# A change to a kernel

A Trainium2 kernel in Tile. Each change is traced through the code before it is run; then its result is given, and at the end why.

## The inputs

From the reference program:

~~~python
D_MODEL = 1024
BATCH = 1
SEQ = 1024
DEPTH = 1
CHUNK = 64
HEAD_DIM = 64
N_HEADS_A = 8
N_HEADS_B = 8
WIDTH_A = N_HEADS_A * HEAD_DIM
WIDTH_B = N_HEADS_B * HEAD_DIM
LEFT_CHUNKS = 8
BAND = (LEFT_CHUNKS + 1) * CHUNK
REL_CLIP = 256
N_REL = 2 * REL_CLIP + 1
SB_BLOCK = 128
D_FF = -(-8 * D_MODEL // (3 * 256)) * 256
IN_COLS = 3 * WIDTH_A + 3 * WIDTH_B + 2 * D_MODEL
DEEPNORM_ALPHA = (2 * DEPTH) ** 0.25
DEEPNORM_BETA = (8 * DEPTH) ** -0.25
LN_EPS = 1e-5
kernel_name = "hybrid_chunk_relbias_stickbreaking_deepnorm"
_drawn_inputs = setup_inputs
def setup_inputs(seed: int = 0) -> dict:
    key = jax.random.key(seed)
    ks = jax.random.split(key, 16)
    D = D_MODEL
    x = jax.random.normal(ks[0], (BATCH, SEQ, D), jnp.float32)
    w_in = jax.random.normal(ks[1], (DEPTH, D, IN_COLS), jnp.float32) * D ** -0.5
    col_scale = jnp.concatenate([
        jnp.ones((2 * WIDTH_A,)), jnp.full((WIDTH_A,), DEEPNORM_BETA),
        jnp.ones((2 * WIDTH_B,)), jnp.full((WIDTH_B,), DEEPNORM_BETA),
        jnp.ones((2 * D,))]).astype(jnp.float32)
    w_in = w_in * col_scale
    b_gate = 0.01 * jax.random.normal(ks[2], (DEPTH, 2 * D), jnp.float32)
    rel_bias = 0.1 * jax.random.normal(ks[3], (DEPTH, N_HEADS_A, N_REL), jnp.float32)
    w_proj_a = jax.random.normal(ks[4], (DEPTH, WIDTH_A, D), jnp.float32) * WIDTH_A ** -0.5
    w_proj_b = jax.random.normal(ks[5], (DEPTH, WIDTH_B, D), jnp.float32) * WIDTH_B ** -0.5
    w_out = jax.random.normal(ks[6], (DEPTH, D, D), jnp.float32) * (D ** -0.5 * DEEPNORM_BETA)
    ln1_g = 1.0 + 0.02 * jax.random.normal(ks[7], (DEPTH, D), jnp.float32)
    ln1_b = 0.02 * jax.random.normal(ks[8], (DEPTH, D), jnp.float32)
    w_ffn_in = jax.random.normal(ks[9], (DEPTH, D, 2 * D_FF), jnp.float32) * D ** -0.5
    w_ffn_out = jax.random.normal(ks[10], (DEPTH, D_FF, D), jnp.float32) * (D_FF ** -0.5 * DEEPNORM_BETA)
    ln2_g = 1.0 + 0.02 * jax.random.normal(ks[11], (DEPTH, D), jnp.float32)
    ln2_b = 0.02 * jax.random.normal(ks[12], (DEPTH, D), jnp.float32)
    return {"x": x, "w_in": w_in, "b_gate": b_gate, "rel_bias": rel_bias,
            "w_proj_a": w_proj_a, "w_proj_b": w_proj_b, "w_out": w_out,
            "ln1_g": ln1_g, "ln1_b": ln1_b, "w_ffn_in": w_ffn_in,
            "w_ffn_out": w_ffn_out, "ln2_g": ln2_g, "ln2_b": ln2_b}
def setup_inputs(seed=0):
    import zlib
    import numpy as np
    out = dict(_drawn_inputs(seed))
    spreads = {}
    factors = {'b_gate': 64.0,
     'rel_bias': 8.0,
     'w_proj_a': 3.309,
     'ln1_g': 2.749,
     'ln1_b': 2.86,
     'ln2_g': 7.991,
     'ln2_b': 8.159}
    for name, (base, spread) in spreads.items():
        noise = np.random.default_rng([zlib.crc32(name.encode()), seed]).standard_normal(out[name].shape)
        drawn = base * np.exp(spread * noise) if base else spread * noise
        out[name] = __import__('jax').numpy.asarray(drawn.astype(out[name].dtype))
    for name, factor in factors.items():
        out[name] = (out[name] * factor).astype(out[name].dtype)
    return out
~~~

## The kernel

This version passes the check below.

~~~python
from contextlib import ExitStack
import numpy as np
import concourse.bacc as _bacc
import concourse.bass as bass
import concourse.tile as tile
from concourse import bass_utils, mybir
from concourse.masks import make_identity
from concourse._compat import with_exitstack
F32 = mybir.dt.float32
F32R = mybir.dt.float32r
AF = mybir.ActivationFunctionType
ALU = mybir.AluOpType
PSUM = bass.MemoryType.PSUM
DRAM = bass.MemoryType.DRAM
P = 128
S = 1024
D = 1024
KT = D // P
DH = 64
N_PAIR = 4
N_REL = 513
D_FF = 2816
NF = D_FF // P
ALPHA = 2.0 ** 0.25
EPS = 1e-5
BIG = 1e30
HW = 512
LO, HI = slice(0, HW), slice(HW, 2 * HW)
LAG = 2
LEAD = ((6, 7, 9, 9, 10, 10, 11, 11, 12, 12, 13, 13), (7, 8, 9, 9, 10, 10, 11, 11, 12, 12, 13, 14))
FILL = (18.0, 42.0)
SLOTS = dict(bw=9, pt=4, yt=3, qs=2, kh=2, kl=2, v=2, gt=3, kp=4, op=8, xt=16)
BANKS = dict(mm=2, sc=2, tr=3, pv=1)
@with_exitstack
def hybrid_trunk_kernel(ctx: ExitStack, tc, x, xt, w_in, b_gate, rel_bias, w_proj,
                        w_out, ln1_g, ln1_b, w_ffn_in, w_ffn_out, ln2_g, ln2_b, out):
    nc = tc.nc
    cst = ctx.enter_context(tc.tile_pool(name="cst", bufs=1))
    sml = ctx.enter_context(tc.tile_pool(name="sml", bufs=4))
    ps = ctx.enter_context(tc.tile_pool(name="ps", bufs=1, space=PSUM))
    dr = ctx.enter_context(tc.tile_pool(name="dr", bufs=1, space=DRAM))
    pool = ctx.enter_context(tc.tile_pool(name="slots", bufs=1))
    def slot(tag, name, dtype=F32):
        return pool.tile([P, 1024], dtype, tag=tag, name=name, bufs=SLOTS[tag])
    turn_of = {}
    def cycle(tags, name, dtype=F32):
        turn_of[tags] = turn_of.get(tags, -1) + 1
        return slot(tags[turn_of[tags] % len(tags)], name, dtype)
    QKV = ("qs", "kh", "kl", "v")
    def bank(tag, name):
        return ps.tile([P, HW], F32, tag=tag, name=name, bufs=BANKS[tag])
    def dram(name, n):
        return [dr.tile([P, 1024], F32, name=f"{name}{i}") for i in range(n)]
    mm = nc.tensor.matmul
    tr = nc.tensor.transpose
    dma = nc.sync.dma_start
    ident = cst.tile([P, P], F32, name="ident")
    make_identity(nc, ident)
    neghalf = cst.tile([P, 1], F32, name="neghalf")
    nc.gpsimd.memset(neghalf, -0.5)
    bg = cst.tile([P, 16], F32, name="bg")
    q_dr = [dr.tile([2 * P, S], F32, name=f"q_dr{i}") for i in range(8)]
    k_dr = [dr.tile([2 * P, S], F32, name=f"k_dr{i}") for i in range(8)]
    v_dr = dram("v_dr", 16)
    y_dr = dram("y_dr", 8)
    g_dr = dram("g_dr", 16)
    m_dr = dram("m_dr", 8)
    x1_dr = dram("x1_dr", 8)
    h_dr = dram("h_dr", NF)
    SEVEN = [(f0, f0 + 2) for f0 in (2, 6, 10, 14)]
    ORDER = (1, 2, 6, 5, 7, 3, 4)
    s_dr = [[dram(f"s_dr{g}_{hf}_", 7) for hf in range(2)] for g in range(4)]
    rel_dr = dr.tile([8, 896], F32, name="rel_dr")
    def split(dst_h, dst_l, src):
        nc.scalar.copy(dst_h, src)
        nc.vector.tensor_tensor(dst_l, src, dst_h.bitcast(F32), ALU.subtract)
    def mm3(acc, pairs):
        n = len(pairs)
        i = 0
        for lh, ll, rh, rl in pairs:
            mm(acc, lh, rh, start=(i == 0), stop=False)
            mm(acc, lh, rl, start=False, stop=False)
            i += 1
            mm(acc, ll, rh, start=False, stop=(i == n))
    def prep_left(W, nm, src, tag="op"):
        L = W["L"] = slot("gt", f"wL{nm}")
        dma(L, src)
        W["hl"] = split_w(L, f"wl{nm}", tag)
    def split_w(raw, nm, tag):
        h = slot(tag, f"{nm}h", F32R)
        l = slot(tag, f"{nm}l", F32R)
        split(h, l, raw)
        return h, l
    def prep_right(W, nm, src, tag, tag_a=None):
        sub = ALU.subtract
        L = W["L"]
        R = W["R"] = slot("gt", f"wR{nm}")
        dma(R, src)
        ta = slot("kp", f"ta{nm}")
        tb = slot("kp", f"tb{nm}")
        nc.vector.tensor_tensor(ta[:, LO], R[:, LO], L[:, LO], sub)
        nc.vector.tensor_tensor(tb[:, LO], R[:, HI], ta[:, LO], sub)
        nc.vector.tensor_tensor(tb[:, HI], L[:, HI], tb[:, LO], sub)
        W["hb"] = split_w(tb, f"wb{nm}", tag)
        nc.vector.tensor_tensor(ta[:, HI], R[:, HI], R[:, LO], sub)
        W["ha"] = split_w(ta, f"wa{nm}", tag_a or tag)
    def prep_last(W, nm, tag):
        c = slot(tag, f"wc{nm}", F32R)
        split(c[:, LO], c[:, HI], W["R"][:, HI])
        W["c"] = c
    def product(acc, W, ops, p, first):
        if p == 3:
            wh, wl = W["c"][:, LO], W["c"][:, HI]
        else:
            key, half = {1: ("hl", LO), 2: ("hl", HI), 5: ("ha", LO), 7: ("ha", HI),
                         6: ("hb", LO), 4: ("hb", HI)}[p]
            wh, wl = W[key][0][:, half], W[key][1][:, half]
        for kt in range(4):
            ks = slice(kt * P, (kt + 1) * P)
            rh, rl = ops[p][kt]
            for i, (lw, rx) in enumerate(((wh, rh), (wh, rl), (wl, rh))):
                mm(acc, lw[:, ks], rx, start=(first and kt == i == 0),
                   stop=(kt == 3 and i == 2), skip_group_check=not first)
    def pair_steps(nm, W, ops, c, done, xtag="mm"):
        st = {}
        def begin(key, tag, p):
            st[key] = bank(tag, f"{key}{nm}")
            product(st[key], W, ops, p, True)
        def add(dst, src):
            nc.vector.tensor_tensor(dst, src, dst, ALU.add)
        def p1():
            begin("sx", xtag, 1)
            nc.scalar.copy(c("11"), st["sx"])
        def p2():
            begin("sy", "sc", 2)
            add(c("11"), st["sy"])
            done("11", None)
        def p6():
            product(st["sx"], W, ops, 6, False)
            nc.scalar.copy(c("12"), st["sx"])
        def p5():
            begin("sz", "sc", 5)
            nc.scalar.copy(c("22"), st["sz"])
        def p7():
            product(st["sx"], W, ops, 7, False)
            add(c("22"), st["sx"])
            done("22", None)
        def p3():
            product(st["sz"], W, ops, 3, False)
            add(c("12"), st["sz"])
            done("12", None)
        def p4():
            product(st["sx"], W, ops, 4, False)
            done("21", st["sx"])
        return [p1, p2, p6, p5, p7, p3, p4]
    work = []
    for br in range(2):
        for i in range(4):
            work.append(("qk", br * 4 + i, br * 12 + i, br * 12 + 4 + i))
            if i % 2:
                work.append(("v", br * 4 + i - 1, br * 12 + 8 + i - 1, br * 12 + 8 + i))
    N_GATE = 5
    work += [("g", j, 24 + j, 32 + j) for j in range(N_GATE)]
    Wa = [dict() for _ in work]
    def left(i):
        prep_left(Wa[i], f"p{i}", w_in[work[i][2]])
    def right(i):
        prep_right(Wa[i], f"p{i}", w_in[work[i][3]], "op")
        prep_last(Wa[i], f"p{i}", "kp")
    sops = {}
    s_tags = iter(["bw"] * 9 + ["pt"] * 4 + ["yt"] * 3)
    for kt in range(4):
        for nm in ("s24", "s13"):
            sops[nm, kt] = tuple(slot(next(s_tags), f"{nm}{p}{kt}", F32R) for p in "hl")
    order_k = [0, 4, 1, 5, 2, 6, 3, 7]
    xraw = [None] * KT
    for k in order_k:
        xraw[k] = cycle(QKV, f"xraw{k}")
    left(0)
    for k in order_k:
        dma(xraw[k][:, LO], xt[k * P:(k + 1) * P, LO])
    xh = [slot("xt", f"xh{k}", F32R) for k in range(KT)]
    xl = [slot("xt", f"xl{k}", F32R) for k in range(KT)]
    for k in order_k:
        split(xh[k][:, LO], xl[k][:, LO], xraw[k][:, LO])
    R0 = slot("gt", "wRp0")
    dma(R0, w_in[work[0][3]])
    Wa[0]["hr"] = split_w(R0, "wrp0", "op")
    for k in order_k[:2]:
        dma(xraw[k][:, HI], xt[k * P:(k + 1) * P, HI])
    left(1)
    for k in order_k[2:]:
        dma(xraw[k][:, HI], xt[k * P:(k + 1) * P, HI])
    for k in order_k:
        split(xh[k][:, HI], xl[k][:, HI], xraw[k][:, HI])
    for kt in range(4):
        a, b = xraw[kt], xraw[kt + 4]
        s13 = slot("kp", f"s13_{kt}")
        s24 = slot("kp", f"s24_{kt}")
        nc.vector.tensor_tensor(s13[:, LO], a[:, HI], b[:, HI], ALU.add)
        nc.vector.tensor_tensor(s24[:, LO], s13[:, LO], a[:, LO], ALU.subtract)
        nc.vector.tensor_tensor(s24[:, HI], b[:, LO], s24[:, LO], ALU.subtract)
        nc.vector.tensor_tensor(s13[:, HI], a[:, LO], a[:, HI], ALU.subtract)
        for src, nm in ((s24, "s24"), (s13, "s13")):
            split(*sops[nm, kt], src)
    def s_op(nm, half):
        return [tuple(t[:, half] for t in sops[nm, kt]) for kt in range(4)]
    ops_x = {1: [(xh[k][:, LO], xl[k][:, LO]) for k in range(4)],
             2: [(xh[k][:, LO], xl[k][:, LO]) for k in range(4, 8)],
             4: [(xh[k][:, HI], xl[k][:, HI]) for k in range(4, 8)],
             5: s_op("s13", LO), 7: s_op("s13", HI), 6: s_op("s24", LO), 3: s_op("s24", HI)}
    def small_inputs():
        rel_sb = cycle(QKV, "rel_sb")[0:8, 0:896]
        rel_in = cycle(QKV, "rel_in")[0:8, 0:N_REL]
        dma(rel_in, rel_bias)
        nc.vector.tensor_copy(rel_sb[:, 383:896], rel_in[:, ::-1])
        nc.vector.tensor_copy(rel_sb[:, 0:383], rel_in[:, 512:513].to_broadcast([8, 383]))
        dma(rel_dr, rel_sb)
        dma(bg, b_gate)
    def store_hl(d, hi, lo):
        for h in range(2):
            rows = slice(h * DH, (h + 1) * DH)
            dma(d[h * P:h * P + DH], hi[rows].bitcast(F32))
            dma(d[h * P + DH:(h + 1) * P], lo[rows])
    def project_plain(i):
        W, pair = Wa[i], work[i][1]
        accs = {}
        for half in (LO, HI):
            for side, key in enumerate(("hl", "hr")):
                tag = "pv" if side and half == HI else "tr"
                acc = accs[side, half.start] = bank(tag, f"plain{side}_{half.start}")
                wh, wl = W[key]
                mm3(acc, [(wh[:, k * P:(k + 1) * P], wl[:, k * P:(k + 1) * P],
                           xh[k][:, half], xl[k][:, half]) for k in (0, 4, 1, 5, 2, 6, 3, 7)])
        def take():
            for side, (scale, d) in enumerate(((-0.125, q_dr), (1.0, k_dr))):
                h = cycle(QKV, f"hi{side}_{i}", F32R)
                t = cycle(QKV, f"lo{side}_{i}")
                for half in (LO, HI):
                    acc = accs[side, half.start]
                    nc.scalar.activation(h[:, half], acc, AF.Copy, scale=scale)
                    nc.vector.scalar_tensor_tensor(t[:, half], acc, scale,
                                                   h[:, half].bitcast(F32),
                                                   ALU.mult, ALU.subtract)
                store_hl(d[pair], h, t)
        return take
    def project(i):
        kind, pair = work[i][:2]
        tl = {}
        def tile_of(side):
            if side not in tl:
                tl[side] = cycle(QKV, f"c{side}_{i}")
            return tl[side]
        def c(name):
            return tile_of(name[1])[:, (LO, HI)[int(name[0]) - 1]]
        def out_qk(side):
            scale = (-0.125 if pair < 4 else 0.125) if side == "1" else 1.0
            t = tl[side]
            h = cycle(QKV, f"hi{side}_{i}", F32R)
            nc.scalar.activation(h, t, AF.Copy, scale=scale)
            nc.vector.scalar_tensor_tensor(t, t, scale, h.bitcast(F32), ALU.mult, ALU.subtract)
            d = (q_dr, k_dr)[side == "2"]
            store_hl(d[pair], h, t)
        def out_v(side):
            pr = pair + int(side) - 1
            vs = [cycle(QKV, f"v{pr}_{h}", F32R).rearrange("p (t c) -> p t c", t=8)
                  for h in range(2)]
            for hf in range(2):
                tp = bank("tr", f"vtp{pr}_{hf}")
                for j in range(4):
                    o = hf * HW + j * P
                    tr(tp[:, j * P:(j + 1) * P], tl[side][:, o:o + P], ident)
                t3 = tp.rearrange("p (t c) -> p t c", t=4)
                ts_ = slice(4 * hf, 4 * hf + 4)
                for h in range(2):
                    split(vs[h][:, ts_, 0:DH], vs[h][:, ts_, DH:P],
                          t3[:, :, h * DH:(h + 1) * DH])
            for h in range(2):
                dma(v_dr[2 * pr + h].rearrange("p (t c) -> p t c", t=8), vs[h].bitcast(F32))
        def out_g(side):
            dma(g_dr[2 * pair + int(side) - 1], tl[side])
        out = dict(qk=out_qk, v=out_v, g=out_g)[kind]
        def done(name, acc):
            if name == "21":
                nc.scalar.copy(c("21"), acc)
                out("1")
            elif name == "12":
                out("2")
        return pair_steps(f"p{i}", Wa[i], ops_x, c, done)
    def run_pairs(steps, left, right, also=lambda i: None, first=2, aside=lambda i: None,
                  then=lambda: None):
        n = len(steps)
        for j in range(first):
            steps[j][0]()
            steps[j][1]()
        then()
        for i in range(n):
            rest = steps[i][2:] if i < first else steps[i]
            for j, p in enumerate(rest):
                p()
                if j == 0 and i + 1 < n:
                    right(i + 1)
                if j == 1 and i + 2 < n:
                    left(i + 2)
                aside(i)
            also(i)
    def load_w(srcs, name, raw, hl, lo_eng):
        r = raw(f"wr_{name}")
        hi = hl(f"wh_{name}", F32R)
        lo = hl(f"wl_{name}", F32R)
        srcs = srcs if isinstance(srcs, list) else [(slice(0, 1024), srcs)]
        for cs, src in srcs:
            dma(r[:, cs], src)
        nc.scalar.copy(hi, r)
        lo_eng.tensor_tensor(lo, r, hi.bitcast(F32), ALU.subtract)
        return hi, lo
    def of(tag):
        return lambda name, dtype=F32: slot(tag, name, dtype)
    def load_gate(i, lo_eng):
        return load_w(w_in[24 + (i % 2) * 8 + i // 2], f"g{i}", of("op"), of("op"), lo_eng)
    def gate(i, w):
        gt = slot("gt", f"gate{i}")
        for hf, cs in enumerate((LO, HI)):
            acc = bank("mm", f"gps{i}_{hf}")
            for k in range(KT):
                ks = slice(k * P, (k + 1) * P)
                for j, (lw, rx) in enumerate(((w[0], xh), (w[0], xl), (w[1], xh))):
                    mm(acc, lw[:, ks], rx[k][:, cs], start=(k == j == 0),
                       stop=(k == KT - 1 and j == 2))
                    yield 1.0
            nc.scalar.copy(gt[:, cs], acc)
        dma(g_dr[i], gt)
    left(2)
    take = project_plain(0)
    right(1)
    take()
    run_pairs([project(i) for i in range(1, len(work))], lambda i: left(i + 1) if i > 1 else None,
              lambda i: right(i + 1), lambda i: small_inputs() if i == 2 else None)
    first_gate = 2 * N_GATE
    first_w = load_gate(first_gate, nc.vector)
    def load_qk(hd):
        i, h = hd["i"], hd["h"]
        n = 2 * i + h
        q, k = (d[i][h * P:(h + 1) * P] for d in (q_dr, k_dr))
        for key, part in (("qs", None), ("kh", 0), ("kl", DH)):
            t = hd[key] = slot(key, f"{key}{n}", F32R)
            if part is None:
                dma(t.bitcast(F32), q)
            else:
                for half in (slice(0, DH), slice(DH, P)):
                    dma(t[half].bitcast(F32), k[part:part + DH])
        if hd["br"] == 0:
            hd["bias"] = rel_bias_tile(hd["n"])
    def load_v(hd):
        n = 2 * hd["i"] + hd["h"]
        t = slot("v", f"v{n}", F32R)
        dma(t.bitcast(F32), v_dr[n])
        hd["v"] = t.rearrange("p (t c) -> p t c", t=8)
    def scores(name, hd, b, c0, n):
        q = hd["qs"][:, b * P:(b + 1) * P]
        ksl = slice(b * P + c0, b * P + c0 + n)
        sc = bank("sc", name)
        mm(sc[:, 0:n], q, hd["kh"][:, ksl], start=True, stop=False)
        mm(sc[:, 0:n], q, hd["kl"][:, ksl], start=False, stop=True)
        return sc
    def weight_tiles(nm, g):
        if g == 0:
            return [slot("bw", f"w_{nm}_{i}") for i in range(4)]
        t = [slot("bw", f"w_{nm}_{i}") for i in range(2)]
        return [t[0][:, 0:512], t[0][:, 512:896], t[1][:, 0:256], t[1][:, 256:384]]
    def rel_bias_tile(head):
        braw = slot("kp", f"braw{head}")
        src = rel_dr[head:head + 1, 0:640]
        dma(braw[:, 0:640],
            bass.AP(tensor=src.tensor, offset=src.offset, ap=[[1, P], [1, 640]]))
        bias = slot("kp", f"bias{head}")
        nc.scalar.activation(bias[:, 0:640], braw[:, 0:640][:, ::-1], AF.Copy, scale=-1.0)
        nc.gpsimd.memset(bias[0:DH, 576:640], BIG)
        nc.gpsimd.memset(bias[DH:P, 0:DH], BIG)
        return bias
    def soft_block(hd, b, s):
        nm = f"a{hd['n']}_{b}"
        bias = hd["bias"]
        w = min(5, 8 - b) * P
        st = sml.tile([P, 4], F32, name=f"st_{nm}", tag="st", bufs=8)
        cuts = [(0, 320), (320, 320)] if w == 640 else [(0, w)]
        for i, (c0, n) in enumerate(cuts):
            sc = scores(f"sc_{nm}_{i}", hd, b, c0, n)
            nc.vector.tensor_tensor_reduce(
                out=s[:, c0:c0 + n], in0=sc[:, 0:n], in1=bias[:, c0:c0 + n],
                op0=ALU.add, op1=ALU.min, scale=1.0,
                scalar=(3.0e38 if i == 0 else st[:, 0:1]), accum_out=st[:, i:i + 1])
        m = len(cuts) - 1
        nc.scalar.activation(s[:, 0:w], s[:, 0:w], AF.Exp, bias=st[:, m:m + 1],
                             scale=-1.0, accum_out=st[:, 2:3])
        nc.vector.reciprocal(st[:, 3:4], st[:, 2:3])
        nc.gpsimd.tensor_scalar(s[:, 0:w], s[:, 0:w], st[:, 3:4], 0.0, ALU.mult, ALU.add)
    aside = []
    def ident_ps():
        if not aside:
            aside.append(bank("tr", "ident_ps"))
            nc.vector.memset(aside[0], 0.0)
            nc.vector.tensor_copy(aside[0][:, 0:P], ident)
        return aside[0]
    def stick_block(hd, b, be):
        nm = f"b{hd['n']}_{b}"
        w = (8 - b) * P
        kp = slot("kp", f"kp_{nm}")
        nc.gpsimd.memset(be[:, 0:1], 0.0)
        c1 = max((4 - b) * P, 320)
        cuts = [(0, c1), (c1, w - c1)] if b < 4 else [(0, w)]
        for c0, n in cuts:
            sc = scores(f"sc_{nm}_{c0}", hd, b, c0, n)
            e = c0 + n
            m0 = max(c0, 1)
            nc.scalar.activation(kp[:, c0:e], sc[:, 0:n], AF.Sigmoid, scale=-1.0)
            nc.scalar.activation(be[:, m0:e], sc[:, m0 - c0:n], AF.Sigmoid)
            if c0 == 0:
                nc.vector.tensor_tensor_scan(kp[:, 0:P], kp[:, 0:P], ident_ps()[:, 0:P], 0.0,
                                             ALU.mult, ALU.add)
            s0 = max(c0, P)
            if s0 < e:
                nc.vector.tensor_tensor_scan(kp[:, s0:e], kp[:, s0:e], ident_ps()[:, 0:e - s0],
                                             kp[:, s0 - 1:s0], ALU.mult, ALU.bypass)
            nc.gpsimd.tensor_tensor(be[:, m0:e], be[:, m0:e], kp[:, m0 - 1:e - 1], ALU.mult)
    later = []
    def value_steps(hd, g, wt):
        br, h = hd["br"], hd["h"]
        reach = (4, 8)[br]
        q0 = 4 * g
        nm = f"{'ab'[br]}{hd['n']}_{g}"
        pv = []
        kbs = [4, 5, 6, 7, 3, 2, 1, 0] if g == 0 else [7, 6, 5, 4]
        steps = []
        for i, kb in enumerate(kbs):
            lo_q = max(q0, kb - reach)
            hi_q = min(q0 + 3, kb)
            n = (hi_q - lo_q + 1) * P
            pts = []
            def turn(kb=kb, lo_q=lo_q, hi_q=hi_q, n=n, pts=pts):
                tp = bank("tr", f"tp_{nm}_{kb}")
                for qb in range(lo_q, hi_q + 1):
                    tr(tp[:, (qb - lo_q) * P:(qb - lo_q + 1) * P],
                       wt[qb - q0][:, (kb - qb) * P:(kb - qb + 1) * P], ident)
                pt = slot("pt", f"pt_{nm}_{kb}", F32R)
                split(pt[:, 0:n], pt[:, HW:HW + n], tp[:, 0:n])
                pts.append(pt)
            def mult(i=i, kb=kb, lo_q=lo_q, n=n, pts=pts):
                v = hd["v"]
                if i == 0:
                    pv.append(bank("pv", f"pv_{nm}"))
                last = i == len(kbs) - 1
                cs = slice((lo_q - q0) * P, (lo_q - q0) * P + n)
                pt = pts[0]
                mm(pv[0][:, cs], v[:, kb, :], pt[:, 0:n], start=(i == 0), stop=False)
                mm(pv[0][:, cs], v[:, kb, :], pt[:, HW:HW + n], start=False, stop=last)
                if last:
                    yt = hd["yt"]()
                    r = slice(h * DH, (h + 1) * DH)
                    gs = slice(g * HW, (g + 1) * HW)
                    if hd["i"] == 7:
                        nc.scalar.copy(yt[r, gs], pv[0][DH:P])
                        nc.vector.tensor_tensor(yt[r, gs], pv[0][0:DH], yt[r, gs], ALU.add)
                    else:
                        if g == 0:
                            hd["yv"] = slot("yt", f"yv_{nm}")
                        yv = hd["yv"]
                        both, other = (yt, yv) if h == 0 else (yv, yt)
                        nc.scalar.copy(both[:, gs], pv[0])
                        dma(other[r, gs], both[(DH, 0)[h]:(P, DH)[h], gs])
                        def add():
                            nc.gpsimd.tensor_tensor(yt[r, gs], yt[r, gs], yv[r, gs], ALU.add)
                            if h == 1 and g == 1:
                                dma(y_dr[hd["i"]], yt)
                        later.append([3, add])
            steps.append((turn, mult))
        return steps
    def fill_all():
        w = first_w
        for i in range(first_gate, 16):
            nxt = load_gate(i + 1, nc.gpsimd) if i < 15 else load_proj(0, 0, "op", nc.gpsimd)
            yield from gate(i, w)
            w = nxt
        for i in range(4):
            reload_y(i, nc.gpsimd)
        for cc in range(4):
            nxt = load_proj(0, cc + 1, "op", nc.gpsimd) if cc < 3 else None
            for j in range(2):
                c = 2 * cc + j
                t = slot("gt", f"gA{c}")
                reload_gate(t, c, 0)
                for hf, cs in enumerate((LO, HI)):
                    acc = bank("mm", f"yAps{c}_{hf}")
                    for k in range(4):
                        ks = slice(j * HW + k * P, j * HW + (k + 1) * P)
                        for n, (lw, rx) in enumerate(((w[0], yh), (w[0], yl), (w[1], yh))):
                            mm(acc, lw[:, ks], rx[k][:, cs], start=(k == n == 0),
                               stop=(k == 3 and n == 2))
                            yield 1.0
                    nc.vector.tensor_tensor(t[:, cs], acc, t[:, cs], ALU.mult)
                if c < KEEP:
                    dma(m_dr[c], t)
                else:
                    kept[c] = t
            if cc < 3:
                reload_y(4 + cc, nc.gpsimd)
            w = nxt
    def load_proj(br, cc, raw, eng):
        return load_w([(cs, w_proj[2 * cc + j][:, br * HW:(br + 1) * HW])
                       for j, cs in enumerate((LO, HI))], f"y{br}_{cc}", of(raw), of("op"), eng)
    KEEP, kept = 5, {}
    yh, yl = [None] * 8, [None] * 8
    def reload_y(i, eng):
        raw = slot("op", f"yraw{i}")
        dma(raw, y_dr[i])
        yh[i] = slot("xt", f"yh{i}", F32R)
        yl[i] = slot("xt", f"yl{i}", F32R)
        nc.scalar.copy(yh[i], raw)
        eng.tensor_tensor(yl[i], raw, yh[i].bitcast(F32), ALU.subtract)
    def reload_gate(t, c, br):
        dma(t, g_dr[2 * c + br])
        col = br * 8 + c
        nc.scalar.activation(t, t, AF.Sigmoid, bias=bg[:, col:col + 1])
    fill = fill_all()
    state = dict(t=0.0, done=False)
    def fill_until(t):
        while state["t"] < t and not state["done"]:
            try:
                state["t"] += next(fill)
            except StopIteration:
                state["done"] = True
    heads = []
    last_yt = []
    for i in range(8):
        ytile = []
        def yt_of(i=i, ytile=ytile):
            if not ytile:
                ytile.append(slot("yt", f"yt{i}"))
                last_yt[:] = ytile
            return ytile[0]
        for h in range(2):
            heads.append(dict(br=i // 4, h=h, n=(i % 4) * 2 + h, yt=yt_of, i=i))
    wunits, vsteps = [], []
    for hd in heads:
        for g in range(2):
            box = []
            for j in range(4):
                def unit(hd=hd, g=g, j=j, box=box):
                    if j == 0:
                        box.extend(weight_tiles(f"{'ab'[hd['br']]}{hd['n']}_{g}", g))
                    (soft_block, stick_block)[hd["br"]](hd, 4 * g + j, box[j])
                wunits.append(unit)
            for st in range(8 - 4 * g):
                vsteps.append((hd, g, st, box))
    wi = 0
    pend = []
    steps_of = {}
    nhead = 12
    goal = 0.0
    load_qk(heads[0])
    load_qk(heads[1])
    load_v(heads[0])
    for si, (hd, g, st, box) in enumerate(vsteps):
        hidx, pos = si // nhead, si % nhead
        if hidx < 14 and pos == 8:
            load_qk(heads[hidx + 2])
        if hidx < 15 and pos == 4:
            load_v(heads[hidx + 1])
        while wi < min(hidx * 8 + LEAD[hd["br"]][pos], len(wunits)):
            wunits[wi]()
            wi += 1
        if st == 0:
            steps_of[(hidx, g)] = value_steps(hd, g, box)
        turn, mult = steps_of[(hidx, g)][st]
        for item in list(later):
            item[0] -= 1
            if item[0] == 0:
                later.remove(item)
                item[1]()
        turn()
        last = goal
        goal += FILL[hd["br"]] / nhead
        fill_until(0.5 * (last + goal))
        pend.append(mult)
        if len(pend) > LAG:
            pend.pop(0)()
        fill_until(goal)
    for m_ in pend:
        m_()
    yh[7], yl[7] = slot("xt", "yh7", F32R), slot("xt", "yl7", F32R)
    split(yh[7], yl[7], last_yt[0])
    fill_until(1e9)
    mh, ml = [], []
    for c in range(8):
        m_slot = of("bw") if c < 4 else lambda name, dtype: cycle(QKV, name, dtype)
        mh.append(m_slot(f"mh{c}", F32R))
        ml.append(m_slot(f"ml{c}", F32R))
    acc_t = [slot(tag, f"acc{tt}") for tt, tag in enumerate(["pt"] * 4 + ["yt"] * 3 + ["bw"])]
    for n, c in enumerate((6, 7, 5, 4, 0, 1, 2, 3)):
        if n % 2 == 0:
            w = load_proj(1, c // 2, "op", nc.vector)
        gB = slot("kp", f"gB{c}")
        reload_gate(gB, c, 1)
        if c in kept:
            mA = kept[c]
        else:
            mA = slot("op", f"mA{c}")
            dma(mA, m_dr[c])
        for hf, cs in enumerate((LO, HI)):
            acc = bank("sc", f"yBps{c}_{hf}")
            mm3(acc, [(w[0][:, ks], w[1][:, ks], yh[4 + k][:, cs], yl[4 + k][:, cs])
                      for k, ks in ((k, slice((c % 2) * HW + k * P, (c % 2) * HW + (k + 1) * P))
                                    for k in range(4))])
            nc.vector.tensor_tensor(gB[:, cs], acc, gB[:, cs], ALU.mult)
            nc.vector.tensor_tensor(mA[:, cs], gB[:, cs], mA[:, cs], ALU.add)
            split(mh[c][:, cs], ml[c][:, cs], mA[:, cs])
    def bcast(src, t):
        dma(t, bass.AP(tensor=src.tensor, offset=src.offset, ap=[[0, P], [1, D]]))
        return t
    def layer_norm(t, g, b, name, quick, done=lambda cs: None):
        st = sml.tile([P, 12], F32, name=f"bn_{name}", tag="bn")
        mv = sml.tile([P, 3], F32, name=f"mv_{name}", tag="mv")
        for hf in range(2):
            nc.vector.bn_stats(st[:, 6 * hf:6 * hf + 6], t[:, hf * HW:(hf + 1) * HW])
        nc.vector.bn_aggr(mv[:, 0:2], st)
        nc.vector.tensor_scalar(mv[:, 2:3], mv[:, 1:2], EPS, None, ALU.add)
        nc.gpsimd.tensor_tensor(mv[:, 2:3], mv[:, 2:3], neghalf, ALU.pow)
        nc.vector.scalar_tensor_tensor(t, t, mv[:, 0:1], g, ALU.subtract, ALU.mult)
        if quick:
            for cs in (LO, HI):
                nc.vector.scalar_tensor_tensor(t[:, cs], t[:, cs], mv[:, 2:3], b[:, cs],
                                               ALU.mult, ALU.add)
                done(cs)
        else:
            nc.scalar.activation(t, t, AF.Copy, scale=mv[:, 2:3])
            nc.gpsimd.tensor_tensor(t, t, b, ALU.add)
            done(slice(0, D))
    ops_1 = {p: [] for p in range(1, 8)}
    x1raw, x1low, ops_21 = [], [], []
    def x1_operands(hf, acc_t):
        for kt in range(4):
            tps = []
            for k in (kt, kt + 4):
                tp = bank("tr", f"x1ps{hf}_{k}")
                for j in range(4):
                    tr(tp[:, j * P:(j + 1) * P], acc_t[4 * hf + j][:, k * P:(k + 1) * P], ident)
                tps.append(tp)
            if hf == 0:
                raw = slot("op", f"x1raw{kt}")
                for i in range(2):
                    o = slot("xt", f"x1A1{i}_{kt}", F32R)
                    split(o[:, LO], o[:, HI], tps[i])
                    nc.scalar.copy(raw[:, (LO, HI)[i]], tps[i])
                    ops_1[1 + i].append((o[:, LO], o[:, HI]))
                x1raw.append(raw)
            else:
                low = slot("kp", f"x1low{kt}")
                for i, (o, to) in enumerate(((cycle(QKV, f"x1A21_{kt}", F32R), ops_21),
                                             (slot("pt", f"x1A22_{kt}", F32R), ops_1[4]))):
                    split(o[:, LO], o[:, HI], tps[i])
                    nc.scalar.copy(low[:, (LO, HI)[i]], tps[i])
                    to.append((o[:, LO], o[:, HI]))
                x1low.append(low)
        if hf == 0:
            return
        put, sub = nc.vector.tensor_tensor, ALU.subtract
        def split_two(src, pa, pb, tags, kt):
            h = cycle(tags, f"x1S{pa}{pb}h_{kt}", F32R)
            l = cycle(tags, f"x1S{pa}{pb}l_{kt}", F32R)
            split(h, l, src)
            ops_1[pa].append((h[:, LO], l[:, LO]))
            ops_1[pb].append((h[:, HI], l[:, HI]))
        for kt in range(4):
            raw, low = x1raw[kt], x1low[kt]
            put(low[:, HI], low[:, LO], low[:, HI], ALU.add)
            put(low[:, LO], raw[:, LO], low[:, LO], sub)
            put(raw[:, LO], low[:, HI], raw[:, LO], sub)
            put(raw[:, HI], raw[:, HI], raw[:, LO], sub)
            split_two(raw, 6, 3, ("xt",), kt)
        for kt in range(4):
            split_two(x1low[kt], 7, 5, QKV, kt)
    for tt in range(8):
        dma(acc_t[tt], x[tt * P:(tt + 1) * P, :])
    g1 = bcast(ln1_g, slot("kp", "ln1g"))
    b1 = bcast(ln1_b, slot("kp", "ln1b"))
    Wf = [dict() for _ in range(NF)]
    def left_f(f):
        prep_left(Wf[f], f"f{f}", w_ffn_in[f], "bw" if f == 2 else "op")
    def right_f(f):
        prep_right(Wf[f], f"f{f}", w_ffn_in[NF + f], "bw")
        if f > 1:
            prep_last(Wf[f], f"f{f}", "op")
    def plain_half(half, x1):
        accs = []
        for key, tag in (("hl", "mm"), ("hr", "sc")):
            accs.append(bank(tag, f"plain{key}_{half.start}f"))
            wh, wl = Wf[0][key]
            mm3(accs[-1], [(wh[:, k * P:(k + 1) * P], wl[:, k * P:(k + 1) * P], *x1[k])
                           for k in (0, 4, 1, 5, 2, 6, 3, 7)])
        nc.scalar.activation(gt0[:, half], accs[0], AF.Silu)
        nc.vector.tensor_tensor(h0[:, half], accs[1], gt0[:, half], ALU.mult)
    def plain_rest():
        plain_half(HI, ops_21 + ops_1[4])
        dma(h_dr[0], h0)
    def up_steps(f):
        tl = {}
        def c(name):
            if name == "12":
                if "h" not in tl:
                    tl["h"] = cycle(("yt", "yt", "yt", "bw"), f"h{f}")
                return tl["h"][:, LO]
            if "t" not in tl:
                tl["t"] = slot(("yt", "yt", "bw")[f] if f < 3 else "kp", f"gt{f}")
            return tl["t"][:, LO if name == "11" else HI]
        def done(name, acc):
            if name == "11":
                nc.scalar.activation(c("11"), c("11"), AF.Silu)
            elif name == "12":
                nc.vector.tensor_tensor(c("12"), c("12"), c("11"), ALU.mult)
            elif name == "21":
                h = tl["h"]
                nc.scalar.activation(h[:, HI], acc, AF.Silu)
                nc.vector.tensor_tensor(h[:, HI], h[:, HI], c("22"), ALU.mult)
                if f in pair_of:
                    h_tiles[f] = h
                    if f % 2:
                        pieces.extend(left_sums(f - 1))
                else:
                    dma(h_dr[f], h)
        return pair_steps(f"f{f}", Wf[f], ops_1, c, done, "pv" if f == 2 else "mm")
    pair_of = {f + d: (g, i) for g, fs in enumerate(SEVEN) for i, f in enumerate(fs)
               for d in range(2)}
    h_tiles, pieces = {}, []
    def left_sums(f):
        g, i = pair_of[f]
        a, b = h_tiles.pop(f), h_tiles.pop(f + 1)
        def out(p, src):
            def piece():
                o = slot("op", f"sl{f}_{p}", F32R)
                o4 = o.rearrange("p (t k c) -> p t k c", t=2, k=2)
                split(o4[:, :, 0, :], o4[:, :, 1, :], src.rearrange("p (t c) -> p t c", t=2))
                for hf, cs in enumerate((LO, HI)):
                    dma(s_dr[g][hf][ORDER.index(p)][:, i * HW:(i + 1) * HW],
                        o[:, cs].bitcast(F32))
            return piece
        def put(dst, in0, in1, op):
            return lambda: nc.vector.tensor_tensor(dst, in0, in1, op)
        a_lo, a_hi, b_lo, b_hi = a[:, LO], a[:, HI], b[:, LO], b[:, HI]
        return [out(1, a_lo), out(4, b_hi),
                put(b_hi, a_hi, b_hi, ALU.add), put(a_hi, a_lo, a_hi, ALU.subtract),
                out(5, b_hi), put(a_lo, b_hi, a_lo, ALU.subtract), out(2, b_lo),
                out(7, a_hi), put(b_lo, b_lo, a_lo, ALU.subtract), out(6, a_lo), out(3, b_lo)]
    def next_piece(i):
        if pieces:
            pieces.pop(0)()
    for half_k in range(2):
        wo = [load_w(w_out[(4 * half_k + j) * P:(4 * half_k + j + 1) * P, :], f"o{half_k}_{j}",
                     of("gt"), of("xt"), nc.vector) for j in range(4)]
        if half_k == 1:
            left_f(0)
            R0 = slot("gt", "wRf0")
            dma(R0, w_ffn_in[NF])
            Wf[0]["hr"] = split_w(R0, "wrf0", "bw")
            left_f(1)
            right_f(1)
        for tt in range(8):
            ts_ = slice(tt * P, (tt + 1) * P)
            for hf, cs in enumerate((LO, HI)):
                acc = bank("mm" if hf == 0 else "sc", f"ops{half_k}_{tt}_{hf}")
                mm3(acc, [(mh[4 * half_k + j][:, ts_], ml[4 * half_k + j][:, ts_],
                           wo[j][0][:, cs], wo[j][1][:, cs]) for j in range(4)])
                nc.vector.scalar_tensor_tensor(
                    acc_t[tt][:, cs], acc_t[tt][:, cs], ALPHA if half_k == 0 else 1.0, acc,
                    ALU.mult, ALU.add)
            if half_k == 1:
                layer_norm(acc_t[tt], g1, b1, f"1_{tt}", tt % 4 >= 2)
                dma(x1_dr[tt], acc_t[tt])
                if tt % 4 == 3:
                    x1_operands(tt // 4, acc_t)
                if tt == 3:
                    left_f(2)
    h0, gt0 = slot("yt", "h0"), slot("yt", "gt0")
    plain_half(LO, ops_1[1] + ops_1[2])
    prep_last(Wf[1], "f1", "op")
    run_pairs([up_steps(f) for f in range(1, NF)], lambda i: left_f(i + 1) if i > 1 else None,
              lambda i: right_f(i + 1), first=2, aside=next_piece, then=plain_rest)
    acc_t = [slot("op", f"x1_{tt}") for tt in range(8)]
    def load_plain(f0, f1, tags):
        hs = []
        take = lambda name, dtype: cycle(tags, name, dtype)
        for f in range(f0, f1):
            hs.append(load_w(h_dr[f], f"h{f}", of("gt"), take, nc.vector) +
                      load_w(w_ffn_out[f * P:(f + 1) * P, :], f"fo{f}", of("gt"), take,
                             nc.vector))
        return hs
    def down_plain(hs, tt, evac):
        ts_ = slice(tt * P, (tt + 1) * P)
        for hf, cs in enumerate((LO, HI)):
            acc = bank("mm" if hf == 0 else "tr", f"fps{hs[0][0].name}_{tt}_{hf}")
            mm3(acc, [(hh[:, ts_], hl[:, ts_], oh[:, cs], ol[:, cs]) for hh, hl, oh, ol in hs])
            evac(acc_t[tt][:, cs], acc)
    def add_to(dst, acc):
        nc.vector.tensor_tensor(dst, acc, dst, ALU.add)
    def right_sums(g, Ws, tags):
        def take(name):
            return cycle(tags, name, F32R)
        def split_to(W, key, src, nm):
            W[key] = take(f"{nm}h"), take(f"{nm}l")
            split(*W[key], src)
        def load(f, tag, cs):
            t = slot(tag, f"wd{tag}{f}")
            for j, dst in enumerate((LO, HI)):
                dma(t[:, dst], w_ffn_out[(f + j) * P:(f + j + 1) * P, cs])
            return t
        sub = ALU.subtract
        put = nc.vector.tensor_tensor
        for f, W in zip(SEVEN[g], Ws):
            L, R = load(f, "gt", LO), load(f, "yt", HI)
            split_to(W, "12", L, f"wdl{f}")
            yield
            put(L[:, LO], R[:, LO], L[:, LO], sub)
            nc.gpsimd.tensor_tensor(R[:, LO], R[:, HI], R[:, LO], sub)
            yield
            c = W["c"] = take(f"wdc{f}")
            split(c[:, LO], c[:, HI], R[:, HI])
            yield
            put(R[:, HI], R[:, HI], L[:, LO], sub)
            put(L[:, HI], L[:, HI], R[:, HI], sub)
            yield
            split_to(W, "54", L, f"wda{f}")
            yield
            split_to(W, "76", R, f"wdb{f}")
            yield
    def load_left(g, hf):
        ls = {}
        for n, p in enumerate(ORDER):
            t = ls[p] = cycle(LEFT, f"sd{g}_{hf}_{p}", F32R)
            dma(t.bitcast(F32), s_dr[g][hf][n])
        return ls
    def down_seven(g, hf, Ws, ls, between):
        bx, by = {}, {}
        key = {1: ("12", LO), 2: ("12", HI), 5: ("54", LO), 4: ("54", HI), 7: ("76", LO),
               6: ("76", HI)}
        for p in ORDER:
            for j in range(2):
                tt = 2 * hf + j
                nm = f"{g}_{tt}"
                up, lo = acc_t[tt], acc_t[tt + 4]
                if p == 1:
                    bx[j] = bank(("mm", "tr")[hf], f"dx{nm}")
                elif p in (2, 5):
                    by[j] = bank("sc" if p == 5 else ("tr", "pv")[j], f"d{'yz'[p == 5]}{nm}")
                acc = by[j] if p in (2, 5, 3) else bx[j]
                first = p in (1, 2, 5)
                for i, W in enumerate(Ws):
                    if p == 3:
                        wh, wl = W["c"][:, LO], W["c"][:, HI]
                    else:
                        wh, wl = (w[:, key[p][1]] for w in W[key[p][0]])
                    o = i * HW + j * P
                    lh, ll = ls[p][:, o:o + P], ls[p][:, o + 256:o + 256 + P]
                    for n, (a, b) in enumerate(((lh, wh), (lh, wl), (ll, wh))):
                        mm(acc, a, b, start=(first and i == n == 0), stop=(i == n - 1 == 1),
                           skip_group_check=not first)
                for dst in {1: [up[:, LO]], 2: [up[:, LO]], 6: [up[:, HI]], 5: [lo[:, HI]],
                            7: [lo[:, HI]], 3: [up[:, HI]], 4: [lo[:, LO]]}[p]:
                    add_to(dst, acc)
            between()
    LEFT = ("bw",) * 4 + ("kp",) + ("bw",) * 5 + ("kp",) * 3
    right_tags = [QKV * 2 + ("pt",) * 4 + ("xt",) * 2, ("xt",) * 14]
    first = load_plain(0, 2, ("bw", "bw", "kp", "kp", "bw", "bw", "bw", "kp"))
    Wd = [[dict(), dict()] for _ in SEVEN]
    make = right_sums(0, Wd[0], right_tags[0])
    for tt in range(8):
        dma(acc_t[tt], x1_dr[tt])
        down_plain(first, tt, lambda dst, acc: nc.vector.scalar_tensor_tensor(
            dst, dst, ALPHA, acc, ALU.mult, ALU.add))
        for _ in range(2):
            next(make, None)
    left = load_left(0, 0)
    for g in range(4):
        if g < 3:
            make = right_sums(g + 1, Wd[g + 1], right_tags[(g + 1) % 2])
        for hf in range(2):
            ls = left
            if (g, hf) != (3, 1):
                left = load_left(g + hf, 1 - hf)
            down_seven(g, hf, Wd[g], ls, lambda: next(make, None))
    last = load_plain(18, NF, QKV * 2 + ("pt",) * 4 + ("bw",) * 4)
    norm2 = [bcast(src, slot("yt", f"ln2{n}")) for src, n in ((ln2_g, "g"), (ln2_b, "b"))]
    for tt in range(8):
        down_plain(last, tt, add_to)
        layer_norm(acc_t[tt], *norm2, f"2_{tt}", tt == 7,
                   lambda cs: dma(out[tt * P:(tt + 1) * P, cs], acc_t[tt][:, cs]))
def granules(w):
    k, n = w.shape[0] // P, w.shape[1] // P
    return np.ascontiguousarray(w.reshape(k, P, n, P).transpose(2, 1, 0, 3).reshape(n, P, k * P))
def layout(inputs):
    arr = {n: np.asarray(a)[0] for n, a in inputs.items()}
    x = arr["x"][::-1]
    arrs = dict(
        x=x, xt=x.T, w_in=granules(arr["w_in"]), b_gate=arr["b_gate"].reshape(16, P).T,
        rel_bias=arr["rel_bias"],
        w_proj=granules(np.concatenate([arr["w_proj_a"], arr["w_proj_b"]])),
        w_out=arr["w_out"], ln1_g=arr["ln1_g"], ln1_b=arr["ln1_b"],
        w_ffn_in=granules(arr["w_ffn_in"]), w_ffn_out=arr["w_ffn_out"],
        ln2_g=arr["ln2_g"], ln2_b=arr["ln2_b"])
    return {n: np.ascontiguousarray(a) for n, a in arrs.items()}
def kernel(**inputs):
    arrs = layout(inputs)
    nc = _bacc.Bacc("TRN2", target_bir_lowering=False, num_devices=1,
                     dynamic_dma_scratch_size=1024)
    ap = {n: nc.dram_tensor(f"in_{n}_dram", a.shape, mybir.dt.from_np(a.dtype),
                            kind="ExternalInput").ap() for n, a in arrs.items()}
    o = nc.dram_tensor("out_0_dram", (1, S, D), F32, kind="ExternalOutput").ap()
    with tile.TileContext(nc) as tc:
        hybrid_trunk_kernel(tc, **ap, out=o[0])
    r = bass_utils.run_bass_kernel_spmd(
        nc, [{f"in_{n}_dram": a for n, a in arrs.items()}], core_ids=[0])
    return np.ascontiguousarray(r.results[0]["out_0_dram"][:, ::-1, :])
~~~

## The check

Each version is built for the chip and then run in the instruction-level simulator with its race detector on. The run must end, and the outputs must be finite and agree with the reference within bounds. A version can fail by a data race, a semaphore race, a deadlock, NaN or inf, wrong values, a read of memory that it has not written, or a refusal by the build. The simulator fills memory that was never written with NaN and refuses most reads of bytes that still belong to an earlier tile. Tile gives a tile its slot at its first write; tiles of one tag take their slots in the order in which the code first writes them, while other ready work may be reordered; a deadlock over slots is found when the kernel is built.

## Change 1, to the kernel above

~~~diff
--- before.py
+++ after.py
@@ -58,6 +58,8 @@
     make_identity(nc, ident)
     neghalf = cst.tile([P, 1], F32, name="neghalf")
     nc.gpsimd.memset(neghalf, -0.5)
+    one = cst.tile([P, 1], F32, name="one")
+    nc.gpsimd.memset(one, 1.0)
     bg = cst.tile([P, 16], F32, name="bg")
     q_dr = [dr.tile([2 * P, S], F32, name=f"q_dr{i}") for i in range(8)]
     k_dr = [dr.tile([2 * P, S], F32, name=f"k_dr{i}") for i in range(8)]
@@ -393,7 +395,7 @@
         m = len(cuts) - 1
         nc.scalar.activation(s[:, 0:w], s[:, 0:w], AF.Exp, bias=st[:, m:m + 1],
                              scale=-1.0, accum_out=st[:, 2:3])
-        nc.vector.reciprocal(st[:, 3:4], st[:, 2:3])
+        nc.gpsimd.tensor_tensor(st[:, 3:4], one, st[:, 2:3], ALU.divide)
         nc.gpsimd.tensor_scalar(s[:, 0:w], s[:, 0:w], st[:, 3:4], 0.0, ALU.mult, ALU.add)
     aside = []
     def ident_ps():
@@ -416,12 +418,11 @@
             nc.scalar.activation(kp[:, c0:e], sc[:, 0:n], AF.Sigmoid, scale=-1.0)
             nc.scalar.activation(be[:, m0:e], sc[:, m0 - c0:n], AF.Sigmoid)
             if c0 == 0:
-                nc.vector.tensor_tensor_scan(kp[:, 0:P], kp[:, 0:P], ident_ps()[:, 0:P], 0.0,
+                nc.vector.tensor_tensor_scan(kp[:, 0:e], kp[:, 0:e], ident_ps()[:, 0:e], 0.0,
                                              ALU.mult, ALU.add)
-            s0 = max(c0, P)
-            if s0 < e:
-                nc.vector.tensor_tensor_scan(kp[:, s0:e], kp[:, s0:e], ident_ps()[:, 0:e - s0],
-                                             kp[:, s0 - 1:s0], ALU.mult, ALU.bypass)
+            else:
+                nc.vector.tensor_tensor_scan(kp[:, c0:e], kp[:, c0:e], ident_ps()[:, 0:n],
+                                             kp[:, c0 - 1:c0], ALU.mult, ALU.bypass)
             nc.gpsimd.tensor_tensor(be[:, m0:e], be[:, m0:e], kp[:, m0 - 1:e - 1], ALU.mult)
     later = []
     def value_steps(hd, g, wt):
~~~

### Trace

1. The diff by hunk.
 - Hunk 1: adds `one`, a [128, 1] F32 tile in pool `cst` (bufs=1), filled by a GpSimd memset with 1.0.
 - Hunk 2: in `soft_block`, `st[:, 3:4]` is now written by a GpSimd `tensor_tensor` divide of `one` by `st[:, 2:3]`. The Vector `reciprocal` goes away.
 - Hunk 3: in `stick_block`, the first cut gets one scan over `kp[:, 0:e]` against `ident_ps()[:, 0:e]` with (mult, add). Later cuts get one scan over `kp[:, c0:e]` with `initial = kp[:, c0 - 1:c0]` and (mult, bypass). No tag, bank count or semaphore line changes.

2. Hunk 1, space. The slots come to 9+4+3+2+2+2+2+3+4+8+16 = 55 tiles of 4096 B, which is 225280 B. With padding to 32 B, `cst` holds ident 512, neghalf 32 and bg 64. `sml` holds st 8 × 32 = 256, bn 4 × 64 = 256 and mv 4 × 32 = 128. The old total is 226528 B and the new one 226560 B. The Trainium skill's SBUF page gives 224 KiB active per partition, 229376 B, less the DMA scratch. The kernel sets `dynamic_dma_scratch_size=1024`; read as bytes per partition, that leaves about 228,200 B. The margin is about 1,600 B, so the extra 32 B fit.

3. Hunk 1, lifetime. Does `one` share a slot with another constant? It has its own name in a bufs=1 pool, as `neghalf` does, and nothing else in the body binds the name `one`. Its writer is `nc.gpsimd.memset(one, 1.0)` before any block runs, covering all 128 partitions and the single column. Every later read falls inside those bytes.

4. Hunk 2, operands. The shapes are out [128,1], in0 [128,1] and in1 [128,1], all F32 and all in SBUF: `st` comes from `sml` and `one` from `cst`. GpSimd cannot touch PSUM, and none of these is PSUM. Is a two-tensor ALU op of this sort accepted on the engine? The printed `nc.gpsimd.tensor_tensor(mv[:, 2:3], mv[:, 2:3], neghalf, ALU.pow)` uses the same form on the same shapes with another arithmetic op. The Trainium skill does not say whether divide is on GpSimd's list, so a small doubt stays open here.

5. Hunk 2, value. The operand order is in0 / in1 = 1 / sum, which is what the reciprocal gave; the reverse order would have been wrong. The denominator is the Exp accumulator. The exponent is `-s + min`, where `min` is chained through `scalar=st[:, 0:1]` for the second cut, and `m = len(cuts) - 1` selects the final minimum. The smallest element therefore gives exp(0) = 1 and the sum is at least 1. Masked entries with BIG give 0. There is no divide by zero.

6. Hunk 2, order. The chain is ScalarE Exp (writes `st[:, 2:3]`), GpSimd divide (reads it, writes `st[:, 3:4]`), GpSimd `tensor_scalar` (reads `st[:, 3:4]` as pointer scalar). Before, Vector sat in the middle. Which wait replaces the Vector-to-GpSimd one? The first edge is cross-engine, and Tile derives it from the recorded accesses to `st`. The second is a read after write on one engine. Consecutive Pool instructions are no barrier between Q7 cores, but core k serves partitions 16k to 16k+15 of both instructions, so each core reads only what it wrote itself. Tile also tracks the RAW on the tile. The `tensor_scalar` still reads `s` after the Exp through its own dependency.

7. Hunk 2, slot reuse. `st` has 8 buffers. The ninth block's first write, by Vector's `tensor_tensor_reduce`, must follow the release of one of the eight before it. The last reader was already the GpSimd `tensor_scalar`, so no new kind of holder appears and no cycle arises: GpSimd's divide waits only on the Exp of its own block.

8. Hunk 3, ranges. `ident_ps` is a bank of [128, 512]. For branch B:
 - b=0: w=1024, c1=512, cuts (0,512), (512,512).
 - b=1: w=896, c1=384, cuts (0,384), (384,512).
 - b=2: w=768, c1=max(256,320)=320, cuts (0,320), (320,448).
 - b=3: w=640, c1=320, cuts (0,320), (320,320).
 - b=4: one cut (0,512). b=7: one cut (0,128).
 The largest e on the c0 == 0 path is 512 and the largest n on the other is 512. Both end exactly at the bank's edge or before it.

9. Hunk 3, value in the first cut. Are columns 128 and up of the bank zero? `nc.vector.memset(aside[0], 0.0)` clears all 512 columns, then `tensor_copy(aside[0][:, 0:P], ident)` fills the first 128. On partition p the state is 0 until column p, becomes kp·0 + 1 = 1 there, and is multiplied by kp afterwards. For columns 128 to e-1 the step is kp·state + 0, which equals the old kp·state with bypass. The old second scan started from `kp[:, 127:128]`, the same fp32 value the state now carries on. For b=7 the old code ran only the first scan, and the new one is identical.

10. Hunk 3, later cuts. There c0 is at least 320, so the old `s0 = max(c0, P)` was c0 and `e - s0` was n. The new `else` branch issues the same instruction with the same initial column, written by the first scan of this block. Could the scalar be stale, since both are Vector work? It is a RAW on `kp` that Tile sees, and ScalarE's sigmoid writes begin at column c0 and leave column c0-1 alone.

11. Hunk 3, reads of `kp`. The first cut's sigmoid writes `kp[:, 0:e]` in full before the scan covers exactly that range. Then `be[:, m0:e]` multiplies by `kp[:, m0 - 1:e - 1]`, all scanned. For c0=320 the read begins at column 319, scanned in the previous cut. No unwritten byte is reached.

12. Hunk 3, engine and bank rules. The scan takes data0 from SBUF and data1 from PSUM, one PSUM tensor input, within the VectorE limit. The `ident_ps` bank has Vector alone as writer and reader. The `tr` tag keeps that bank plus two others, and the point of its first write in program order is unchanged, so the order in which the tiles take the banks is the same.

13. Weighing. The scan merge is an algebraic identity with every index inside 512 columns. The riskiest new access is the GpSimd divide feeding the GpSimd `tensor_scalar`; it is closed by the same partitions on the same core and by Tile's dependency on `st[:, 3:4]`. What remains is whether divide is accepted on that engine, where the `pow` line is favourable evidence. The forecast is a pass.

Verdict before the run: it passes the check (chance of passing: 88 in 100).

### Result

The version was refused by the build.

~~~text
AssertionError: tensor_tensor on nc.gpsimd: divide with in0 dt.float32, in1 dt.float32 and out dt.float32 has no Pool-engine datapath: with a floating-point out the Pool engine runs only pow, or add, subtract and mult on floating-point inputs (neuron-cc: NCC_IBIR766 "the Pool engine only supports pow/add/subtract/mult for float TensorTensor", or NCC_IXCG966 / NCC_IXCG083 when in0 is a 32- or 64-bit integer); use nc.vector.tensor_tensor
  line 918, in kernel: hybrid_trunk_kernel(tc, **ap, out=o[0])
  line 571, in hybrid_trunk_kernel: wunits[wi]()
  line 552, in unit: (soft_block, stick_block)[hd["br"]](hd, 4 * g + j, box[j])
  line 398, in soft_block: nc.gpsimd.tensor_tensor(st[:, 3:4], one, st[:, 2:3], ALU.divide)
~~~

## Trying a fix

The build refuses `nc.gpsimd.tensor_tensor(st[:, 3:4], one, st[:, 2:3], ALU.divide)` in `soft_block`: with a floating-point out, the Pool engine runs only pow, add, subtract and mult. Both inputs and the out are float32. Change 1 brought this line in when it moved the Vector reciprocal to GpSimd. Step 4 left divide as an open doubt and took the `neghalf` line as favourable evidence, but that line uses pow, which is on the list. A repair must give 1 / sum by a permitted op. Raising `st[:, 2:3]` to the power -1 does so and stays on GpSimd, whereas the message's `nc.vector` would undo the move. The constant must then be -1.0 and stand second, as `neghalf` does. No other printed line uses divide.

~~~diff
--- before.py
+++ after.py
@@ -59,6 +59,6 @@
     neghalf = cst.tile([P, 1], F32, name="neghalf")
     nc.gpsimd.memset(neghalf, -0.5)
-    one = cst.tile([P, 1], F32, name="one")
-    nc.gpsimd.memset(one, 1.0)
+    negone = cst.tile([P, 1], F32, name="negone")
+    nc.gpsimd.memset(negone, -1.0)
     bg = cst.tile([P, 16], F32, name="bg")
     q_dr = [dr.tile([2 * P, S], F32, name=f"q_dr{i}") for i in range(8)]
@@ -396,5 +396,5 @@
         nc.scalar.activation(s[:, 0:w], s[:, 0:w], AF.Exp, bias=st[:, m:m + 1],
                              scale=-1.0, accum_out=st[:, 2:3])
-        nc.gpsimd.tensor_tensor(st[:, 3:4], one, st[:, 2:3], ALU.divide)
+        nc.gpsimd.tensor_tensor(st[:, 3:4], st[:, 2:3], negone, ALU.pow)
         nc.gpsimd.tensor_scalar(s[:, 0:w], s[:, 0:w], st[:, 3:4], 0.0, ALU.mult, ALU.add)
     aside = []
~~~

The patched line has the engine, op, dtype and operand order of the accepted `neghalf` line, so the refusal should go. The base is a sum of at least 1, so the power -1 is finite and equals the reciprocal up to rounding. The constant still takes one 32 B column, and the chain from Exp to `tensor_scalar` is unchanged. What remains is the merged scan in `stick_block`, which this build never reached; its ranges end within 512 columns. A pass is likely. Chance of passing: 92 in 100.

The patched version passed the check.

The run confirms that pow with `negone` builds on the Pool engine and gives values within bounds; it also confirms the merged scans, though no run tested them alone. The patched version was not run on a chip. The patch cures the fault, adds no order and keeps both halves of the change. One detail in the cause: "favourable evidence" is step 13's wording; step 4 called the line "the same form on the same shapes with another arithmetic op".

## Why change 1 failed

The deciding rule comes from the build's message: it is a list of the operations that a floating-point Pool `tensor_tensor` may run, and it holds whatever the shapes, memory and values are. Before the change the quotient came from `nc.vector.reciprocal(st[:, 3:4], st[:, 2:3])`, so no division stood on the Pool engine.

On a chip. The build refuses this version, so no program exists and nothing reaches a chip.

The trace in hindsight. Step 4 asked the right question and left it open with "a small doubt". Step 13 then called the `pow` line "favourable evidence". A build that accepts pow says nothing of divide, because each operation is permitted by itself. What the `pow` line did offer was a way to write the reciprocal, as a power of -1, with an operation already seen to build.

A survey of the printed code would have shown that the other `gpsimd.tensor_tensor`, `lo_eng.tensor_tensor` and `eng.tensor_tensor` calls use pow, mult, add or subtract, and that before the change the division stood on Vector as `reciprocal`. Divide was thus the one operation with no precedent on that engine. That was a strong warning, though not the rule itself.

Step 13 also ranked the same-engine read after write as the riskiest new access, when the unverified operation was the greater risk. The patched version keeps that access, from the Pool `tensor_tensor` to the Pool `tensor_scalar`, and passed.

The space count of step 2 and the scan ranges of step 8 hold. The identity of step 9 is right, and the patched version ran with it. The quotient of step 5 is right as arithmetic; the divide itself was never run, and the power gave it instead.

To carry over. When an arithmetic instruction moves to GpSimd, check the exact ALU operation with its dtypes against what that engine's `tensor_tensor` accepts; a different operation that builds there, such as pow, is no evidence for divide, though it may be able to express the same value.
